# A change to a kernel

A Trainium2 kernel in raw Bass. Each change is traced through the code before it is run; then its result is given, and at the end why.

## The inputs

From the reference program:

~~~python
D_MODEL = 2048
BATCH = 1
SEQ = 256
DEPTH = 1
MLA_HEADS = 16
MLA_Q_RANK = 512
MLA_KV_RANK = 256
MLA_NOPE_DIM = 128
MLA_ROPE_DIM = 64
MLA_V_DIM = 128
ROPE_THETA = 10000.0
SWA_Q_HEADS = 32
SWA_KV_HEADS = 4
SWA_HEAD_DIM = 64
SWA_GROUP = SWA_Q_HEADS // SWA_KV_HEADS
WINDOW = 128
BLOCK = 128
REL_BUCKETS = 32
REL_MAX_DIST = 128
D_FF = 5632
CONV_WIDTH = 3
N_BRANCHES = 2
EPS = 1e-6
MLA_WIDTH = MLA_HEADS * MLA_V_DIM
SWA_WIDTH = SWA_Q_HEADS * SWA_HEAD_DIM
SWA_KV_WIDTH = SWA_KV_HEADS * SWA_HEAD_DIM
IN_SPLITS = (MLA_Q_RANK, MLA_KV_RANK, MLA_ROPE_DIM, SWA_WIDTH, SWA_KV_WIDTH, SWA_KV_WIDTH, N_BRANCHES * D_MODEL)
IN_COLS = MLA_Q_RANK + MLA_KV_RANK + MLA_ROPE_DIM + SWA_WIDTH + 2 * SWA_KV_WIDTH + N_BRANCHES * D_MODEL
HEAD_DIM = 128
GRID_W = 64
Q_BLOCK = 128
A_Q_HEADS = 8
A_KV_HEADS = 2
A_GROUP = A_Q_HEADS // A_KV_HEADS
B_HEADS = 8
WIN_ROWS_MAX = 8
WIN_COLS = 16
A_WIDTH = A_Q_HEADS * HEAD_DIM
B_WIDTH = B_HEADS * HEAD_DIM
D_FF_2 = 4 * D_MODEL
def setup_inputs(seed=0):
    out = dict(first_inputs(seed))
    for name, value in second_inputs(seed + 1).items():
        if name != "x":
            out[name + "_2"] = value
    return out
def setup_inputs(seed=0):
    import zlib
    import numpy as np
    out = dict(_drawn_inputs(seed))
    spreads = {}
    factors = {'ffn_conv_b': 8.0,
     'q_norm_2': 8.0,
     'k_norm_2': 8.0,
     'pre_ple_norm_2': 7.006,
     'post_ple_norm_2': 2.73,
     'rel_pos_bias_2': 6.293}
    for name, (base, spread) in spreads.items():
        noise = np.random.default_rng([zlib.crc32(name.encode()), seed]).standard_normal(out[name].shape)
        drawn = base * np.exp(spread * noise) if base else spread * noise
        out[name] = __import__('jax').numpy.asarray(drawn.astype(out[name].dtype))
    for name, factor in factors.items():
        out[name] = (out[name] * factor).astype(out[name].dtype)
    return out
~~~

## The kernel

This version passes the check below. Parts that the changes do not touch are left out, as marked.

~~~python
import math
from contextlib import ExitStack
import numpy as np
import concourse.bass as bass
from concourse import mybir
F32 = mybir.dt.float32
F32R = mybir.dt.float32r
ALU = mybir.AluOpType
ACT = mybir.ActivationFunctionType
AX_X = mybir.AxisListType.X
P = 128
SEQ = 256
TB = SEQ // P
D = 2048
KT = D // P
# ... lines 16 to 18 left out
H1A, H1B = 32, FF1 // P - 32
H2A = FF2 // P // 2
MLA_HEADS = 16
SWA_HEADS = 32
# ... lines 23 to 25 left out
COLS = 512
UNIT = 2048
# ... lines 28 to 33 left out
HEAD_SCALE = 1.0 / math.sqrt(128)
BAND = 3 * P
# ... lines 36 to 43 stand in the diff
_u = 0
for _n, (_c, _) in STAGES.items():
    UNIT0[_n] = _u
    _u += _c
UNITS = _u
# ... lines 49 to 59 stand in the diff
               ("dn2a", 4), ("dn2b", 4), ("proj", 4), ("gate", 4)):
    CHUNKS[_n] = _c
# ... lines 62 to 72 left out
N_SWA, N_MLA, N_A2, N_B2 = SWA_HEADS // 2, MLA_HEADS // 2, 4, 4
def attention_jobs(block):
# ... lines 75 to 80 stand in the diff
    units, group = STAGES[name]
    turns = units // group
    if turns > 1:
        with engine.Fori(0, turns) as i:
            for k in range(group):
                body(i, k)
    else:
        for k in range(units):
            body(0, k)
class Steps:
    def __init__(self, engine, sem):
        self.engine, self.sem, self.n, self.i, self.per, self.at = engine, sem, 0, 0, 0, 0
    def loop(self, i, per):
        self.i, self.per, self.at = i, per, 0
# ... lines 95 to 105 left out
def program(nc, stream, x, consts, params, post_gains, bucket_table, bucket_hot, rpb, p_t, out):
    with ExitStack() as ctx:
        base = (nc.sbuf_base + 63) // 64 * 64
        KB = 1024
        def at(name, kb, shape, dtype=F32):
            return nc.alloc_sbuf_tensor_at(name, shape, dtype, offset=base + int(kb * KB))
        def sem(name):
            return ctx.enter_context(nc.semaphore(name))
# ... lines 114 to 116 left out
        xt_hi = at("xt_hi", 64, [P, KT, SEQ], F32R)
        xt_lo = at("xt_lo", 80, [P, KT, SEQ], F32R)
        qs = at("qs", 96, [P, 16, TB, P])
        qn = at("qn", 112, [P, 16, TB, P])
# ... lines 121 to 131 left out
        pr1 = at("pr1", 174, [P, 3, 2, BAND])
# ... lines 133 to 140 stand in the diff
        res = at("res", 112, [P, TB, D])
        hid_hi = at("hid_hi", 128, [P, 32, SEQ], F32R)
        hid_lo = at("hid_lo", 160, [P, 32, SEQ], F32R)
        v2 = at("v2", 128, [P, TB, 1280])
        ka2 = at("ka2", 138, [P, 2, SEQ])
# ... lines 146 to 152 stand in the diff
        hn_a = at("hn_a", 177, [P, SEQ])
        hn_b = at("hn_b", 178, [P, SEQ])
        pr2 = at("pr2", 96, [P, 3, 2, 2, SEQ])
        pt2 = at("pt2", 180, [P, 2, 2, 2, SEQ])
# ... lines 157 to 164 left out
        squares_hid = at("squares_hid", 154, [P, TB, COLS])
        yg_xt = at("yg_xt", 64, [P, TB, D])
        yg_hid = at("yg_hid", 128, [P, TB, D])
        yg_gate = at("yg_gate", 160, [P, TB, D])
        gain_xt = at("gain_xt", 84, [P, D])
        gain_hid = at("gain_hid", 176, [P, D])
        conv = at("conv", 203.5, [P, SEQ])
# ... lines 172 to 178 stand in the diff
        sw_bias = at("sw_bias", 199.5, [P, 2, 2, SEQ])
# ... lines 180 to 182 left out
        ps = ctx.enter_context(nc.psum_tensor("ps", [P, 8, COLS], F32))
        band_dram = nc.dram_tensor("band_bias", (SWA_HEADS, BAND), F32, kind="Internal").ap()
# ... lines 185 to 202 left out
        hi_ready, lo_ready, weights_used = sem("hi_ready"), sem("lo_ready"), sem("weights_used")
        t_act, t_dve, c_act, c_dve = sem("t_act"), sem("t_dve"), sem("c_act"), sem("c_dve")
# ... lines 205 to 207 left out
        added, squared, meaned, rstd_ready, normed = (
            sem(n) for n in ("added", "squared", "meaned", "rstd_ready", "normed"))
# ... lines 210 to 215 left out
        kr_moved, kr_ready, kr_copied, ks_copied = (
            sem(n) for n in ("kr_moved", "kr_ready", "kr_copied", "ks_copied"))
        qr_swapped, qr_ready = sem("qr_swapped"), sem("qr_ready")
        bias_in, bias_masked = [sem("bias_in0"), sem("bias_in1")], sem("bias_masked")
        scored, minus_max, exp_done, denom_ready, p_normed, p_turned = (
# ... lines 221 to 228 stand in the diff
        pe_in, pe_hi_ready, pe_lo_ready, sig_ready, e_ready = (
            sem(n) for n in ("pe_in", "pe_hi_ready", "pe_lo_ready", "sig_ready", "e_ready"))
        out_done, y_squared = sem("out_done"), sem("y_squared")
        def flat(ap):
            return ap.rearrange("p a b -> p (a b)")
        def halves(ap):
            return ap.rearrange("p (a t) -> p a t", t=P)
        block = ctx.enter_context(nc.Block())
# ... lines 237 to 258 left out
        def _(pe):
# ... lines 260 to 275 left out
            def all_tiles_read(name):
                _, a, d = TILES[name]
                pe.wait_ge(t_act, a) if a else None
                pe.wait_ge(t_dve, d) if d else None
            def chunks_read(n):
                if n > 0:
# ... lines 282 to 287 stand in the diff
                    for j in range(2):
                        s = half_at(name, i, k, j)
                        wh = w_hi[:, s, :].rearrange("p (c n) -> p c n", n=P)
                        wl = w_lo[:, s, :].rearrange("p (c n) -> p c n", n=P)
                        hi, lo = acts(k)
                        for c in range(8):
                            kt = 8 * j + c
                            if name in AFTER_NORM and k == 0 and kt % 2 == 0:
                                xt_ready(kt + 2)
                            dst = ps[:, (t0 + k) % 4, 0:SEQ]
# ... lines 298 to 305 stand in the diff
                    ch, g = k // per_chunk, k % per_chunk
                    if g == 0 and (ch >= 1 or not isinstance(i, int)):
                        step = group // per_chunk
                        n = c0 + ch - 1
                        pe.wait_ge(c_act, i * step + n)
# ... lines 311 to 313 left out
                    for j in range(2):
                        s = half_at(name, i, k, j)
                        for c in range(2):
# ... lines 317 to 320 left out
                            for tb in range(TB):
                                dst = ps[:, 4 + 2 * ((c0 + ch) % 2) + tb, :]
                                last = three(dst, (hi, lo), (w_hi, w_lo),
# ... lines 324 to 331 stand in the diff
                counts["norm"] += 1
                all_tiles_read(tiles)
# ... lines 334 to 348 left out
            all_tiles_read("qs")
            t_stage("qs", xt, lambda i, k: tile_free("qs", i, k))
# ... lines 351 to 396 left out
            def narrow(name, hi, lo, first_kt, chunks=range(4)):
                for ch in chunks:
# ... lines 399 to 405 left out
                                         (slice(None), s, slice(kt * COLS, (kt + 1) * COLS)), kt == 0, kt == 1)
# ... lines 407 to 413 stand in the diff
                def scores(n):
                    kind, j = jobs[n]
                    g = g0 + n
                    if n >= 2 and jobs[n - 2][0] == "a2":
                        pe.wait_ge(exp_done, g - 1)
# ... lines 419 to 425 stand in the diff
                            last = mm(bank[:, SEQ:BAND], qs[half, j, 0, :], ks[half, j // 4, 0:P],
# ... lines 427 to 440 left out
                def turn(n):
# ... lines 442 to 444 left out
                        pe.wait_ge(pt_act, g)
# ... lines 446 to 452 stand in the diff
                            pe.transpose(bank[:, P:SEQ], pr[:, 0:P], ident)
# ... lines 454 to 461 left out
                def values(n):
# ... lines 463 to 467 left out
                    if g >= 2:
                        pe.wait_ge(o_act, g - 1)
# ... lines 470 to 476 stand in the diff
                                dst = ps[64 * h:64 * h + 64, 6 + g % 2, 0:SEQ]
# ... lines 478 to 492 left out
                for n in range(len(jobs) + 2):
                    if n + 1 < len(jobs):
                        scores(n + 1)
                    if n >= 2:
# ... lines 497 to 521 stand in the diff
            def ffn(up, down, per_chunk, per_tile):
                all_tiles_read(up)
                if per_tile == 2:
                    def free(i, k):
                        if k >= 4 or not isinstance(i, int):
                            pe.wait_ge(t_dve, i * 4 + (TILES[up][2] + k - 3))
                else:
                    def free(i, k):
                        if k >= 4 or not isinstance(i, int):
                            pe.wait_ge(hid_product, i * 4 + (HID0[up] + k - 3))
# ... lines 532 to 564 left out
            all_tiles_read("qk2")
            for k in range(26):
# ... lines 567 to 573 left out
                for j in range(2):
# ... lines 575 to 581 left out
                    last.then_inc(weights_used, 1)
                if 1 <= k <= 10:
# ... lines 584 to 596 stand in the diff
            pe.wait_ge(pe_lo_ready, 1)
# ... lines 598 to 603 left out
        def _(act):
# ... lines 605 to 614 left out
            def ahead(name, i, k):
                h = 2 * (UNIT0[name] + k) + LEAD
                step = 2 * STAGES[name][1]
                split_hi(h, i, step)
                split_hi(h + 1, i, step)
            def used(name, i, k, j=1):
                act.wait_ge(weights_used, i * (2 * STAGES[name][1]) + (2 * (UNIT0[name] + k) + j + 1))
# ... lines 622 to 632 left out
            def turned_hi(banks):
# ... lines 634 to 636 left out
                for kt in range(KT):
                    act.wait_ge(turned, 8 * e + 4 + kt // 4 + 1)
# ... lines 639 to 649 stand in the diff
                        for tb in range(TB):
                            ins = activation(junk[:, tb, :], y[:, tb, bass.ds(i * (bound * COLS) + ch * COLS, COLS)],
                                             ACT.Square, scale=D ** -0.5,
                                             accum_out=stat[:, bass.ds(i * bound + (tb * 5 + ch), 1)])
                        ins.then_inc(c_act, 1)
                stage_loop(nc.scalar, name, body)
# ... lines 656 to 706 left out
            for k in range(2):
                ahead("kvv", 0, k)
                for j in range(2):
                    ch = 2 * k + j
# ... lines 711 to 717 stand in the diff
                def exponentials(n):
# ... lines 719 to 728 left out
                    for h in range(2):
                        for blk in range(TB):
                            bias = nm[:, 4 * r + 2 * h + blk:4 * r + 2 * h + blk + 1]
                            total = rs[:, 4 * r + 2 * h + blk:4 * r + 2 * h + blk + 1]
                            if blockno == 1:
                                dst = pr1[:, g % 3, h, 0:SEQ] if blk else pr1[:, g % 3, h, SEQ:BAND]
# ... lines 735 to 741 stand in the diff
                                src, scale = dst, 1.0
                            last = activation(dst, src, ACT.Exp, bias=bias, scale=scale, accum_out=total)
                    last.then_inc(exp_done, 1)
                def turned_out(n):
# ... lines 746 to 748 left out
                        act.wait_ge(pv_done, g - 1)
# ... lines 750 to 762 stand in the diff
                        activation(qn[:, 2 * j:2 * j + 2, :, :].rearrange("p h a t -> p (h a t)"), src, ACT.Copy
                                   ).then_inc(o_act, 1)
                    elif kind == "a2":
                        activation(flat(xt_hi[:, 2 * j:2 * j + 2, :]), src, ACT.Copy).then_inc(o_act, 1)
# ... lines 767 to 769 left out
                for n in range(len(jobs) + 2):
                    if n >= 2:
                        turned_out(n - 2)
                    if n < len(jobs):
# ... lines 774 to 797 stand in the diff
# ... lines 798 to 801 left out
                def body(i, k):
                    ahead(name, i, k)
                    if k % 2:
                        n = i * 2 + (HID0[name] + k // 2 + 1)
                        act.wait_ge(conved, n)
                        activation(act_tmp[:, :], conv[:, :], ACT.Gelu_apprx_tanh).then_inc(activated, 1)
                        act.wait_ge(hid_product, n)
                        activation(hid_hi[:, bass.ds(i * 2 + k // 2, 1), :].rearrange("p a t -> p (a t)"),
                                   hid_f[:, :], ACT.Copy).then_inc(hid_hi_ready, 1)
# ... lines 811 to 813 left out
                def body(i, k):
                    ahead(name, i, k)
                    used(name, i, k)
                    n = HID0[name] + k
                    act.wait_ge(hid_product, i * 4 + n)
                    act.wait_ge(hid_hi_ready, i * 4 + n)
                    activation(act_tmp[:, :], ps[:, (TILES[name][0] + k) % 4, 0:SEQ], ACT.Relu).then_inc(t_act, 1)
                    act.wait_ge(t_act, i * 4 + (TILES[name][1] + k + 1))
                    activation(hid_hi[:, bass.ds(i * 4 + k, 1), :].rearrange("p a t -> p (a t)"),
                               act_tmp[:, :], ACT.Square).then_inc(hid_hi_ready, 1)
# ... lines 824 to 826 left out
                def body(i, k):
                    ahead(name, i, k)
                    if k % per_chunk == per_chunk - 1:
                        used(name, i, k)
                        act.wait_ge(c_dve, i * (STAGES[name][1] // per_chunk) + (CHUNKS[name] + k // per_chunk + 1))
                        act.sem_inc(c_act, 1)
# ... lines 833 to 847 left out
            for k in range(26):
# ... lines 849 to 864 left out
                if 1 <= k <= 10:
# ... lines 866 to 869 left out
# ... lines 870 to 877 stand in the diff
            relu_ffn("up2a")
# ... lines 879 to 916 left out
        def _(dve):
# ... lines 918 to 926 left out
            def ahead(name, i, k):
                h = 2 * (UNIT0[name] + k) + LEAD
                stp = 2 * STAGES[name][1]
                split_lo(h, i, stp)
                split_lo(h + 1, i, stp)
            def used(name, i, k, j=1):
                dve.wait_ge(weights_used, i * (2 * STAGES[name][1]) + (2 * (UNIT0[name] + k) + j + 1))
# ... lines 934 to 1013 left out
                    nc.vector.tensor_copy(dst, halves(ps[:, (TILES["qs"][0] + k) % 4, 0:SEQ])[:, :, ::-1]).then_inc(t_dve, 1)
# ... lines 1015 to 1053 left out
            for k in range(2):
                ahead("kvv", 0, k)
                for j in range(2):
                    ch = 2 * k + j
# ... lines 1058 to 1064 stand in the diff
                def maxima(n):
# ... lines 1066 to 1068 left out
                    dve.wait_ge(scored, g + 1)
# ... lines 1070 to 1087 stand in the diff
                        step(nc.vector.tensor_reduce(mm_, pr, AX_X, ALU.max))
                        ts(m, mm_, -1.0, None, ALU.mult).then_inc(minus_max, 1)
# ... lines 1090 to 1137 left out
                def turned_out(n):
                    g = g0 + n
# ... lines 1140 to 1152 stand in the diff
                           ALU.subtract).then_inc(o_dve, 1)
                    else:
                        dve.wait_ge(o_act, g + 1)
# ... lines 1156 to 1159 left out
                for n in range(len(jobs) + 3):
# ... lines 1161 to 1164 left out
                    if blockno == 2 and n >= 3:
# ... lines 1166 to 1201 stand in the diff
                        b = 4 + 2 * ((c0 + ch) % 2)
                        cols = bass.ds(i * (chunks * COLS) + ch * COLS, COLS)
                        if add:
                            tt(y[:, :, cols], ps[:, b:b + 2, :], y[:, :, cols], ALU.add).then_inc(c_dve, 1)
# ... lines 1206 to 1249 left out
                def body(i, k):
                    ahead(name, i, k)
                    used(name, i, k)
                    n = HID0[name] + k + 1
                    dve.wait_ge(t_act, i * 4 + (TILES[name][1] + k + 1))
                    dve.wait_ge(hid_lo_ready, i * 4 + (n - 1))
                    stt(out=hid_f[:, :], in0=ps[:, (TILES[name][0] + k) % 4, 0:SEQ], scalar=0.0, in1=act_tmp[:, :],
                        op0=ALU.max, op1=ALU.mult).then_inc(hid_product, 1)
                    dve.wait_ge(hid_product, i * 4 + n)
                    dve.wait_ge(hid_hi_ready, i * 4 + n)
                    at_ = bass.ds(i * 4 + k, 1)
                    tt(hid_lo[:, at_, :].rearrange("p a t -> p (a t)"), hid_f[:, :],
                       hid_hi[:, at_, :].rearrange("p a t -> p (a t)").bitcast(F32), ALU.subtract
                       ).then_inc(hid_lo_ready, 1)
# ... lines 1264 to 1280 left out
            for k in range(26):
# ... lines 1282 to 1288 left out
                if 1 <= k <= 10:
# ... lines 1290 to 1297 left out
                    tt(hn_a[:, :], hn_a[:, :], hn_b[:, :], ALU.add)
# ... lines 1299 to 1306 stand in the diff
            relu_ffn("up2a")
            take("dn2a", H2A // 4)
            relu_ffn("up2b")
            dve.wait_ge(c_dve, CHUNKS["dn2b"])
# ... lines 1311 to 1342 left out
        def _(pool):
            dma = nc.gpsimd.dma_start
            tt = nc.gpsimd.tensor_tensor
            dma(cst[:, :], consts).then_inc(consts_in, 16)
            dma(par[:, :], params).then_inc(params_in, 16)
            def load_gains(tile, norm, stage):
                pool.wait_ge(weights_used, 2 * UNIT0[stage] + 1)
                src = bass.AP(tensor=post_gains.tensor, offset=norm * D, ap=[[0, P], [1, D]])
                dma(tile[:, :], src).then_inc(post_in, 16)
            dma(table[0:BUCKETS, :], bucket_table).then_inc(table_in, 16)
            dma(hot[:, :], bucket_hot).then_inc(table_in, 16)
# ... lines 1354 to 1383 left out
            dma(res[:, :, :], x.rearrange("(t p) d -> p t d", p=P)).then_inc(res_in, 16)
            power()
            pre_powers()
            load_gains(gain_xt, 1, "dnB")
            power()
            pre_powers()
# ... lines 1390 to 1407 stand in the diff
            load_gains(gain_hid, 2, "wo2")
            power()
            pre_powers()
            load_gains(gain_xt, 3, "dn2b")
            power()
# ... lines 1413 to 1432 left out
    c0 = np.clip(col - 8, 0, 48)[:, None]
# ... lines 1434 to 1459 left out
def _stream(a):
    w = a["w_in"][0]
    cq, ckv, kr, q_s, k_s, v_s, g = np.split(w, np.cumsum([512, 256, 64, 2048, 256, 256]), axis=1)
# ... lines 1463 to 1469 stand in the diff
    pairs = np.stack([_t_units(up[:, :FF1]), _t_units(up[:, FF1:])], 1)
    down = a["ffn_w_down"][0]
    w2 = a["w_in_2"][0]
    qa, ka, va, qb, kb, vb = np.split(w2, np.cumsum([1024, 256, 256, 1024, 1024]), axis=1)
# ... lines 1474 to 1515 left out
~~~

## The check

Each version is built for the chip and then run in the instruction-level simulator with its race detector on. The run must end, and the outputs must be finite and agree with the reference within bounds. A version can fail by a data race, a semaphore race, a deadlock, NaN or inf, wrong values, a read of memory that it has not written, or a refusal by the build. The simulator fills memory that was never written with NaN and refuses most reads of bytes that still belong to an earlier tile.

## Change 1, to the kernel above

~~~diff
--- before.py
+++ after.py
@@ -36,8 +36,8 @@
 RPB_W = 31 + 2 * 48
 STAGES = {
     "cq": (8, 8), "k1": (3, 3), "qs": (16, 4), "qup": (6, 6), "kvk": (2, 2), "kvv": (2, 2),
-    "merge": (64, 4), "wout": (16, 8), "upA": (2 * H1A, 4), "dnA": (H1A, 16), "upB": (2 * H1B, 4),
-    "dnB": (H1B, H1B), "v2": (10, 10), "qk2": (26, 26), "wo2": (16, 8), "up2a": (H2A, 4),
+    "gate0": (2, 2), "merge": (56, 8), "mergeZ": (6, 6), "wout": (16, 8), "upA": (2 * H1A, 4), "dnA": (H1A, 16), "upB": (2 * H1B, 4),
+    "dnB": (H1B, H1B), "v2": (10, 10), "qk2": (26, 26), "wo2": (16, 16), "up2a": (H2A, 4),
     "dn2a": (H2A, 16), "up2b": (H2A, 4), "dn2b": (H2A, 16), "proj": (2, 2), "gate": (16, 16),
 }
 UNIT0 = {}
@@ -49,11 +49,18 @@
 TILES = {}
 _t = _a = _d = 0
 for _n, _c, _ca, _cd in (("k1", 3, 2, 1), ("qs", 16, 8, 8), ("qup", 24, 12, 12), ("kvk", 16, 8, 8),
-                         ("merge", 64, 32, 32), ("upA", 2 * H1A, 0, 2 * H1A), ("upB", 2 * H1B, 0, 2 * H1B),
+                         ("gate0", 2, 2, 0), ("merge", 56, 28, 28), ("mergeZ", 6, 2, 4), ("upA", 2 * H1A, 0, 2 * H1A), ("upB", 2 * H1B, 0, 2 * H1B),
                          ("qk2", 26, 18, 8), ("up2a", H2A, H2A, 0), ("up2b", H2A, H2A, 0)):
     TILES[_n] = (_t, _a, _d)
     _t, _a, _d = (_t + _c + 3) // 4 * 4, _a + _ca, _d + _cd
 TILES["end"] = (_t, _a, _d)
+MERGE = {
+    "gate0": [("gate", 0, 0), ("gate", 0, 1)],
+    "merge": [("gate", 1, 0), ("gate", 1, 1), ("out", 0, 1), ("out", 0, 0),
+              ("gate", 2, 0), ("gate", 2, 1), ("out", 1, 1), ("out", 1, 0)],
+    "mergeZ": [("gate", 1, 0), ("gate", 1, 1), ("out", 0, 1), ("out", 0, 0), ("out", 1, 1), ("out", 1, 0)],
+}
+MERGE_TILE0 = {"gate0": 0, "merge": 0, "mergeZ": 14}
 CHUNKS = {}
 _c = 0
 for _n, _k in (("cq", 2), ("kvv", 4), ("wout", 4), ("dnA", 4), ("dnB", 4), ("v2", 5), ("wo2", 4),
@@ -75,6 +82,9 @@
     if block == 1:
         return [("swa", j) for j in range(N_SWA)] + [("mla", j) for j in range(N_MLA)]
     return [("a2", j) for j in range(N_A2)] + [("b2", j) for j in range(N_B2)]
+def score_pair(block, g):
+    return 2 * (g % 2) if block == 1 else 6 - 2 * (g % 2)
+TURN_BANK, VALUE_BANK = {1: 4, 2: 0}, {1: 6, 2: 2}
 def score_reads(g):
     return g + 1 if g < N_SWA + N_MLA else g + 1 - N_A2
 def stage_loop(engine, name, body):
@@ -133,8 +143,8 @@
         pt1 = at("pt1", 183, [P, 2, 2, BAND])
         os_lo = at("os_lo", 96, [P, 16, SEQ], F32R)
         om_lo = at("om_lo", 112, [P, 16, SEQ], F32R)
-        om_hi = at("om_hi", 128, [P, 16, SEQ], F32R)
-        os_hi = at("os_hi", 144, [P, 16, SEQ], F32R)
+        os_hi = at("os_hi", 128, [P, 16, SEQ], F32R)
+        om_hi = at("om_hi", 144, [P, 16, SEQ], F32R)
         mg_hi = at("mg_hi", 160, [P, 16, SEQ], F32R)
         mg_lo = at("mg_lo", 176, [P, 16, SEQ], F32R)
         y = at("y", 96, [P, TB, D])
@@ -146,7 +156,7 @@
         qa2 = at("qa2", 140, [P, 8, TB, P])
         qb2 = at("qb2", 148, [P, 8, TB, P])
         kb2 = at("kb2", 156, [P, 8, SEQ])
-        nb_bias = at("nb_bias", 164, [P, 2, 2, 2, SEQ])
+        nb_bias = [at(f"nb_bias{j}", kb, [P, 2, 2, SEQ]) for j, kb in enumerate((164, 168, 188, 108))]
         hn_x = at("hn_x", 172, [P, 2, SEQ])
         hn_sq = at("hn_sq", 174, [P, 2, SEQ])
         hn_r = at("hn_r", 176, [P, SEQ])
@@ -172,7 +182,7 @@
         act_tmp = at("act_tmp", 204.5, [P, SEQ])
         hid_f = at("hid_f", 205.5, [P, SEQ])
         kr = at("kr", 203.5, [P, SEQ])
-        sg = at("sg", 203.5, [P, 2, SEQ])
+        sg = at("sg", 199.5, [P, 2, 2, SEQ])
         mg_f = at("mg_f", 205.5, [P, SEQ])
         rope_b = at("rope_b", 205.5, [P, SEQ])
         stat = at("stat", 206.5, [P, 104])
@@ -221,8 +231,9 @@
             sem(n) for n in ("scored", "minus_max", "exp_done", "denom_ready", "p_normed", "p_turned"))
         score_read, sink_exp = sem("score_read"), sem("sink_exp")
         pt_act, pt_dve, pv_done, o_act, o_dve = (sem(n) for n in ("pt_act", "pt_dve", "pv_done", "o_act", "o_dve"))
-        om_hi_ready, om_lo_ready, gate_sig, merged, mg_hi_ready, mg_lo_ready = (
-            sem(n) for n in ("om_hi_ready", "om_lo_ready", "gate_sig", "merged", "mg_hi_ready", "mg_lo_ready"))
+        os_hi_ready, os_lo_ready, om_hi_ready, om_lo_ready, merged, mg_hi_ready, mg_lo_ready = (
+            sem(n) for n in ("os_hi_ready", "os_lo_ready", "om_hi_ready", "om_lo_ready", "merged", "mg_hi_ready",
+                             "mg_lo_ready"))
         conved, activated, hid_product, hid_hi_ready, hid_lo_ready = (
             sem(n) for n in ("conved", "activated", "hid_product", "hid_hi_ready", "hid_lo_ready"))
         hn_scaled, hn_summed, hn_rooted, hn_done = (sem(n) for n in ("hn_scaled", "hn_summed", "hn_rooted", "hn_done"))
@@ -282,6 +293,8 @@
                     pe.wait_ge(c_act, n)
                     pe.wait_ge(c_dve, n)
             def t_stage(name, acts, free):
+                stage_loop(nc.tensor, name, t_body(name, acts, free))
+            def t_body(name, acts, free):
                 t0 = TILES[name][0]
                 def body(i, k):
                     free(i, k)
@@ -298,8 +311,11 @@
                             last = three(dst, (wh, wl), (hi, lo), (slice(None), c), (slice(None), kt),
                                          kt == 0, kt == KT - 1)
                         last.then_inc(weights_used, 1)
-                stage_loop(nc.tensor, name, body)
-            def n_stage(name, per_chunk, hi, lo, ready=None):
+                return body
+            def n_stage(name, per_chunk, hi, lo):
+                chunks_read(CHUNKS[name])
+                stage_loop(nc.tensor, name, n_body(name, per_chunk, hi, lo))
+            def n_body(name, per_chunk, hi, lo, ready=None):
                 c0 = CHUNKS[name]
                 group = STAGES[name][1]
                 def body(i, k):
@@ -324,8 +340,7 @@
                                              (slice(None), kt, slice(tb * P, (tb + 1) * P)), cols,
                                              kt == 0, kt == 4 * per_chunk - 1)
                         last.then_inc(weights_used, 1)
-                chunks_read(c0)
-                stage_loop(nc.tensor, name, body)
+                return body
             counts = {"norm": 0, "job": 0}
             def pre_norm(tiles, chunks, banks):
                 e = counts["norm"]
@@ -407,7 +422,7 @@
                     last.then_inc(weights_used, 1)
             pe.wait_ge(qr_ready, 8)
             narrow("kvv", ct_hi, ct_lo, 4)
-            def attend(blockno):
+            def attend(blockno, between):
                 jobs = attention_jobs(blockno)
                 g0 = counts["job"]
                 counts["job"] += len(jobs)
@@ -419,7 +434,7 @@
                     elif n >= 2:
                         pe.wait_ge(score_read, score_reads(g - 2))
                     for h in range(2):
-                        bank = ps[:, 2 * (g % 2) + h, :]
+                        bank = ps[:, score_pair(blockno, g) + h, :]
                         half = slice(64 * h, 64 * h + 64)
                         if kind == "swa":
                             mm(bank[:, 0:SEQ], qs[half, j, 1, :], ks[half, j // 4, :], start=True, stop=True)
@@ -446,7 +461,7 @@
                     if blockno == 2 and n >= 1:
                         pe.wait_ge(pt_dve, n)
                     for h in range(2):
-                        bank = ps[:, 4 + h, :]
+                        bank = ps[:, TURN_BANK[blockno] + h, :]
                         if blockno == 1:
                             pr = pr1[:, g % 3, h, :]
                             pe.transpose(bank[:, 0:P], pr[:, SEQ:BAND], ident)
@@ -470,7 +485,7 @@
                     if blockno == 2 and n >= 2:
                         pe.wait_ge(o_dve, n - 1)
                     for h in range(2):
-                        dst = ps[:, 6 + g % 2, h * SEQ:(h + 1) * SEQ]
+                        dst = ps[:, VALUE_BANK[blockno] + g % 2, h * SEQ:(h + 1) * SEQ]
                         if blockno == 1:
                             pt = pt1[:, g % 2, h, :]
                             if kind == "swa":
@@ -497,25 +512,37 @@
                         values(n - 2)
                     if 1 <= n <= len(jobs):
                         turn(n - 1)
-            all_tiles_read("merge")
+                    for work in between.get(n - len(jobs) + 1, ()):
+                        work()
+            def merge(name):
+                _, ta, td = TILES[name]
+                ahead_of = {kind: [sum(u[0] == kind for u in MERGE[name][:k]) for k in range(len(MERGE[name]))]
+                            for kind in ("gate", "out")}
+                operands = [(om_hi, om_lo), (os_hi, os_lo)]
+                def free(i, k):
+                    kind, _, branch = MERGE[name][k]
+                    if name == "gate0":
+                        pe.wait_ge(score_read, N_SWA + N_MLA - 1)
+                    elif kind == "gate":
+                        pe.wait_ge(t_act, i * 4 + (ta + ahead_of["gate"][k] - 1))
+                    else:
+                        if name == "mergeZ" and k >= 4:
+                            pe.wait_ge(t_act, ta + k - 3)
+                        elif td + ahead_of["out"][k] > 1 or not isinstance(i, int):
+                            n = td + ahead_of["out"][k] - 1
+                            pe.wait_ge(t_dve, i * 4 + n)
+                        pe.wait_ge(om_lo_ready if branch == 0 else os_lo_ready, 4)
+                return t_body(name, lambda k: (xt_hi, xt_lo) if MERGE[name][k][0] == "gate"
+                              else operands[MERGE[name][k][2]], free)
+            all_tiles_read("gate0")
             chunks_read(6)
             pe.wait_ge(kr_copied, 16)
             pe.wait_ge(ks_copied, 32)
-            attend(1)
+            gate0 = merge("gate0")
+            attend(1, {0: [lambda: gate0(0, 0)], 1: [lambda: gate0(0, 1)]})
             pe.wait_ge(score_read, N_SWA + N_MLA)
-            _, ta, td = TILES["merge"]
-            def merge_free(i, k):
-                if k == 0:
-                    pe.wait_ge(t_act, i * 2 + (ta - 1))
-                elif k == 1:
-                    pe.wait_ge(t_act, i * 2 + ta)
-                elif k == 2:
-                    pe.wait_ge(t_dve, i * 2 + (td - 1))
-                    pe.wait_ge(om_lo_ready, 8)
-                else:
-                    pe.wait_ge(t_dve, i * 2 + td)
-            operands = [(xt_hi, xt_lo), (xt_hi, xt_lo), (om_hi, om_lo), (os_hi, os_lo)]
-            t_stage("merge", lambda k: operands[k], merge_free)
+            for name in ("merge", "mergeZ"):
+                stage_loop(nc.tensor, name, merge(name))
             pe.wait_ge(o_act, N_SWA + N_MLA)
             pe.wait_ge(mg_lo_ready, 16)
             n_stage("wout", 4, mg_hi, mg_lo)
@@ -584,13 +611,19 @@
                     head_sums(k - 1)
             all_tiles_read("up2a")
             pe.wait_ge(hn_done, 10)
-            attend(2)
             jobs = N_SWA + N_MLA + N_A2 + N_B2
-            pe.wait_ge(o_act, jobs)
-            pe.wait_ge(o_dve, N_A2 + N_B2)
-            pe.wait_ge(score_read, score_reads(jobs - 1))
-            pe.wait_ge(exp_done, jobs)
-            n_stage("wo2", 4, xt_hi, xt_lo)
+            def heads_ready(i, k):
+                if k < 4:
+                    pe.wait_ge(o_act, N_SWA + N_MLA + 2 * k + 2)
+                    pe.wait_ge(o_dve, 2 * k + 2)
+                if k == 0:
+                    pe.wait_ge(score_read, score_reads(jobs - 2))
+                if k == 4:
+                    pe.wait_ge(score_read, score_reads(jobs - 1))
+            wo2 = n_body("wo2", 4, xt_hi, xt_lo, heads_ready)
+            attend(2, {0: [lambda: wo2(0, 0)], 1: [lambda: wo2(0, 1)]})
+            for k in range(2, STAGES["wo2"][0]):
+                wo2(0, k)
             pre_norm("up2a", CHUNKS["dn2a"], BANKS_T)
             ffn("up2a", "dn2a", H2A // 4, 1)
             ffn("up2b", "dn2b", H2A // 4, 1)
@@ -639,11 +672,12 @@
                     c = G_PRE + e * KT + kt
                     activation(xt_hi[:, kt, :], ps[:, banks[kt // 2], (kt % 2) * SEQ:(kt % 2 + 1) * SEQ], ACT.Copy,
                                scale=par[:, c:c + 1]).then_inc(xt_hi_ready, 1)
-            def chunk_squares(name, per_chunk, junk):
+            def chunk_squares(name, per_chunk, junk, begun=0):
                 c0 = CHUNKS[name]
                 bound = STAGES[name][1] // per_chunk
                 def body(i, k):
-                    ahead(name, i, k)
+                    if k >= begun:
+                        ahead(name, i, k)
                     if k % per_chunk == per_chunk - 1:
                         ch = k // per_chunk
                         act.wait_ge(c_dve, i * bound + (c0 + ch + 1))
@@ -711,7 +745,7 @@
                     used("kvv", 0, k, j)
                     activation(v1[:, 0, ch * COLS:(ch + 1) * COLS], ps[:, 4 + 2 * ((CHUNKS["kvv"] + ch) % 2), :],
                                ACT.Copy).then_inc(c_act, 1)
-            def attend(blockno):
+            def attend(blockno, between):
                 jobs = attention_jobs(blockno)
                 g0 = counts["job"]
                 counts["job"] += len(jobs)
@@ -735,7 +769,7 @@
                             else:
                                 dst = pr2[:, g % 3, h, blk, :]
                             if kind == "a2":
-                                src, scale = ps[:, 2 * r + h, blk * SEQ:(blk + 1) * SEQ], HEAD_SCALE
+                                src, scale = ps[:, score_pair(blockno, g) + h, blk * SEQ:(blk + 1) * SEQ], HEAD_SCALE
                                 if h == 0 and blk == 0:
                                     act.wait_ge(p_turned, g - 2)
                             else:
@@ -750,13 +784,13 @@
                     if blockno == 1:
                         activation(pt1[:, g % 2, :, :], ps[:, 4:6, 0:BAND], ACT.Copy).then_inc(pt_act, 1)
                     else:
-                        activation(pt2[:, g % 2, 0, :, :].rearrange("p a b -> p (a b)"), ps[:, 4, :], ACT.Copy
+                        activation(pt2[:, g % 2, 0, :, :].rearrange("p a b -> p (a b)"), ps[:, 0, :], ACT.Copy
                                    ).then_inc(pt_act, 1)
                 def outputs(n):
                     kind, j = jobs[n]
                     g = g0 + n
                     act.wait_ge(pv_done, g + 1)
-                    src = ps[:, 6 + g % 2, :]
+                    src = ps[:, VALUE_BANK[blockno] + g % 2, :]
                     if kind == "swa":
                         activation(qs[:, j, :, ::-1], halves(src[:, 0:SEQ]), ACT.Copy).then_inc(o_act, 1)
                     elif kind == "mla":
@@ -774,24 +808,42 @@
                         exponentials(n)
                     if n >= 2:
                         outputs(n - 2)
-            attend(1)
+                    for work in between.get(n - len(jobs) + 1, ()):
+                        work()
+            def outputs_hi(src, dst, q, done):
+                activation(flat(dst[:, 4 * q:4 * q + 4, :]),
+                           src[:, 4 * q:4 * q + 4, :, :].rearrange("p a b c -> p (a b c)"), ACT.Copy).then_inc(done, 1)
+            def os_hi_part(qq):
+                act.wait_ge(scored, N_SWA + N_MLA)
+                act.wait_ge(o_act, N_SWA)
+                for q in qq:
+                    outputs_hi(qs, os_hi, q, os_hi_ready)
+            def merge(name):
+                _, ta, td = TILES[name]
+                def body(i, k):
+                    ahead(name, i, k)
+                    kind, place, branch = MERGE[name][k]
+                    tile = MERGE_TILE0[name] + place
+                    if kind == "gate":
+                        used(name, i, k)
+                        if tile >= 2:
+                            act.wait_ge(merged, i * 2 + (tile - 1))
+                        activation(sg[:, place % 2, branch, :], ps[:, (TILES[name][0] + k) % 4, 0:SEQ], ACT.Sigmoid
+                                   ).then_inc(t_act, 1)
+                    elif branch == 0:
+                        act.wait_ge(merged, i * 2 + (tile + 1))
+                        dst = mg_hi[:, tile:tile + 1, :] if isinstance(i, int) else mg_hi[:, bass.ds(i * 2 + tile, 1), :]
+                        activation(dst.rearrange("p a t -> p (a t)"), mg_f[:, :], ACT.Copy).then_inc(mg_hi_ready, 1)
+                return body
+            gate0 = merge("gate0")
+            attend(1, {0: [lambda: os_hi_part((0, 1)), lambda: gate0(0, 0)],
+                       1: [lambda: os_hi_part((2, 3)), lambda: gate0(0, 1)]})
             act.wait_ge(o_act, N_SWA + N_MLA)
             act.wait_ge(pv_done, N_SWA + N_MLA)
             for q in range(4):
-                for src, dst in ((qn, om_hi), (qs, os_hi)):
-                    activation(flat(dst[:, 4 * q:4 * q + 4, :]),
-                               src[:, 4 * q:4 * q + 4, :, :].rearrange("p a b c -> p (a b c)"), ACT.Copy
-                               ).then_inc(om_hi_ready, 1)
-            def merge(i, k):
-                ahead("merge", i, k)
-                if k < 2:
-                    used("merge", i, k)
-                    activation(sg[:, k, :], ps[:, (TILES["merge"][0] + k) % 4, 0:SEQ], ACT.Sigmoid).then_inc(t_act, 1)
-                if k == 3:
-                    act.wait_ge(merged, i + 1)
-                    activation(mg_hi[:, bass.ds(i, 1), :].rearrange("p a t -> p (a t)"), mg_f[:, :], ACT.Copy
-                               ).then_inc(mg_hi_ready, 1)
-            stage_loop(nc.scalar, "merge", merge)
+                outputs_hi(qn, om_hi, q, om_hi_ready)
+            for name in ("merge", "mergeZ"):
+                stage_loop(nc.scalar, name, merge(name))
             chunk_squares("wout", 4, squares_hid)
             counts["post"] += 1
             row_squares()
@@ -870,8 +922,8 @@
                     activation(hn_r[:, :], ps[:, 4 + n % 4, 0:SEQ], ACT.Sqrt, scale=1.0 / P, bias=eps_col
                                ).then_inc(hn_rooted, 1)
             act.wait_ge(weights_used, 2 * UNIT0["wo2"])
-            attend(2)
-            chunk_squares("wo2", 4, squares_hid)
+            attend(2, {0: [lambda: ahead("wo2", 0, 0)], 1: [lambda: ahead("wo2", 0, 1)]})
+            chunk_squares("wo2", 4, squares_hid, begun=2)
             counts["post"] += 1
             row_squares()
             turned_hi(BANKS_T)
@@ -1058,7 +1110,7 @@
                     used("kvv", 0, k, j)
                     nc.vector.tensor_copy(v1[:, 1, ch * COLS:(ch + 1) * COLS],
                                           ps[:, 5 + 2 * ((CHUNKS["kvv"] + ch) % 2), :]).then_inc(c_dve, 1)
-            def attend(blockno):
+            def attend(blockno, between):
                 jobs = attention_jobs(blockno)
                 g0 = counts["job"]
                 counts["job"] += len(jobs)
@@ -1070,18 +1122,18 @@
                     m = nm[:, 4 * r:4 * r + 4]
                     if kind == "a2":
                         mm_ = mx[:, 6 * r:6 * r + 4]
-                        step(nc.vector.tensor_reduce(mm_, ps[:, 2 * r:2 * r + 2, :].rearrange("p h (b k) -> p h b k", k=SEQ),
+                        step(nc.vector.tensor_reduce(mm_, ps[:, score_pair(2, g):score_pair(2, g) + 2, :].rearrange("p h (b k) -> p h b k", k=SEQ),
                                                      AX_X, ALU.max))
                         ts(m, mm_, -HEAD_SCALE, None, ALU.mult).then_inc(minus_max, 1)
                         return
                     if g >= 3:
                         dve.wait_ge(p_turned, g - 2)
-                    banks = ps[:, 2 * r:2 * r + 2, :]
+                    banks = ps[:, score_pair(blockno, g):score_pair(blockno, g) + 2, :]
                     if kind == "b2":
                         dve.wait_ge(bias_masked, j + 1)
                         pr = pr2[:, g % 3, :, :, :].rearrange("p h b k -> p (h b) k")
                         stt(out=pr2[:, g % 3, :, :, :].rearrange("p h b k -> p h (b k)"), in0=banks, scalar=HEAD_SCALE,
-                            in1=nb_bias[:, j % 2, :, :, :].rearrange("p h b k -> p h (b k)"),
+                            in1=nb_bias[j].rearrange("p h b k -> p h (b k)"),
                             op0=ALU.mult, op1=ALU.add).then_inc(score_read, 1)
                         dve.wait_ge(score_read, score_reads(g))
                         mm_ = mx[:, 6 * r:6 * r + 4]
@@ -1140,13 +1192,13 @@
                     dve.wait_ge(p_turned, g + 1)
                     if g >= 2:
                         dve.wait_ge(pv_done, g - 1)
-                    nc.vector.tensor_copy(pt2[:, g % 2, 1, :, :].rearrange("p a b -> p (a b)"), ps[:, 5, :]
+                    nc.vector.tensor_copy(pt2[:, g % 2, 1, :, :].rearrange("p a b -> p (a b)"), ps[:, 1, :]
                                           ).then_inc(pt_dve, 1)
                 def outputs(n):
                     kind, j = jobs[n]
                     g = g0 + n
                     dve.wait_ge(pv_done, g + 1)
-                    src = ps[:, 6 + g % 2, :]
+                    src = ps[:, VALUE_BANK[blockno] + g % 2, :]
                     if kind == "a2":
                         dve.wait_ge(o_act, g + 1)
                         tt(flat(xt_lo[:, 2 * j:2 * j + 2, :]), src, flat(xt_hi[:, 2 * j:2 * j + 2, :]).bitcast(F32),
@@ -1166,36 +1218,55 @@
                         outputs(n - 3)
                     if 1 <= n <= len(jobs):
                         denominators(n - 1)
-            attend(1)
+                    for work in between.get(n - len(jobs) + 1, ()):
+                        work()
+            def outputs_lo(src, hi, lo, hi_done, done, q):
+                dve.wait_ge(hi_done, q + 1)
+                tt(flat(lo[:, 4 * q:4 * q + 4, :]), src[:, 4 * q:4 * q + 4, :, :].rearrange("p a b c -> p (a b c)"),
+                   flat(hi[:, 4 * q:4 * q + 4, :]).bitcast(F32), ALU.subtract).then_inc(done, 1)
+            def os_lo_part(qq):
+                for q in qq:
+                    outputs_lo(qs, os_hi, os_lo, os_hi_ready, os_lo_ready, q)
+            attend(1, {1: [lambda: ahead("gate0", 0, 0), lambda: os_lo_part((0, 1)), lambda: os_lo_part((2, 3)),
+                           lambda: ahead("gate0", 0, 1)]})
             for q in range(4):
-                for c, (src, hi, lo) in enumerate(((qn, om_hi, om_lo), (qs, os_hi, os_lo))):
-                    dve.wait_ge(om_hi_ready, 2 * q + c + 1)
-                    tt(flat(lo[:, 4 * q:4 * q + 4, :]), src[:, 4 * q:4 * q + 4, :, :].rearrange("p a b c -> p (a b c)"),
-                       flat(hi[:, 4 * q:4 * q + 4, :]).bitcast(F32), ALU.subtract).then_inc(om_lo_ready, 1)
-            _, ta, td = TILES["merge"]
-            def merge(i, k):
-                ahead("merge", i, k)
-                if k >= 2:
-                    used("merge", i, k)
-                    dve.wait_ge(t_act, i * 2 + (ta + k - 1))
-                    tt(sg[:, k - 2, :], ps[:, (TILES["merge"][0] + k) % 4, 0:SEQ], sg[:, k - 2, :], ALU.mult
-                       ).then_inc(t_dve, 1)
-                if k == 3:
-                    dve.wait_ge(t_dve, i * 2 + (td + 2))
-                    tt(mg_f[:, :], sg[:, 0, :], sg[:, 1, :], ALU.add).then_inc(merged, 1)
-                    dve.wait_ge(merged, i + 1)
-                    dve.wait_ge(mg_hi_ready, i + 1)
-                    tt(mg_lo[:, bass.ds(i, 1), :].rearrange("p a t -> p (a t)"), mg_f[:, :],
-                       mg_hi[:, bass.ds(i, 1), :].rearrange("p a t -> p (a t)").bitcast(F32), ALU.subtract
+                outputs_lo(qn, om_hi, om_lo, om_hi_ready, om_lo_ready, q)
+            def merge(name):
+                _, ta, td = TILES[name]
+                outs = [sum(u[0] == "out" for u in MERGE[name][:k]) for k in range(len(MERGE[name]))]
+                def body(i, k):
+                    ahead(name, i, k)
+                    kind, place, branch = MERGE[name][k]
+                    tile = MERGE_TILE0[name] + place
+                    if kind == "gate":
+                        return
+                    used(name, i, k)
+                    dve.wait_ge(t_act, i * 4 + (TILES["gate0"][1] + 2 * tile + 2))
+                    g = sg[:, place % 2, branch, :]
+                    tt(g, ps[:, (TILES[name][0] + k) % 4, 0:SEQ], g, ALU.mult).then_inc(t_dve, 1)
+                    if branch:
+                        return
+                    dve.wait_ge(t_dve, i * 4 + (td + outs[k] + 1))
+                    if isinstance(i, int) or tile:
+                        dve.wait_ge(mg_lo_ready, i * 2 + tile)
+                    tt(mg_f[:, :], sg[:, place % 2, 0, :], sg[:, place % 2, 1, :], ALU.add).then_inc(merged, 1)
+                    dve.wait_ge(merged, i * 2 + (tile + 1))
+                    dve.wait_ge(mg_hi_ready, i * 2 + (tile + 1))
+                    at_ = bass.ds(i * 2 + tile, 1)
+                    tt(mg_lo[:, at_, :].rearrange("p a t -> p (a t)"), mg_f[:, :],
+                       mg_hi[:, at_, :].rearrange("p a t -> p (a t)").bitcast(F32), ALU.subtract
                        ).then_inc(mg_lo_ready, 1)
-            stage_loop(nc.vector, "merge", merge)
-            def take(name, per_chunk, add=False, yg=None, gain=None):
+                return body
+            for name in ("merge", "mergeZ"):
+                stage_loop(nc.vector, name, merge(name))
+            def take(name, per_chunk, add=False, yg=None, gain=None, begun=0):
                 c0 = CHUNKS[name]
                 chunks = STAGES[name][1] // per_chunk
                 if yg is not None:
                     dve.wait_ge(post_in, 16 * (counts["post"] + 1))
                 def body(i, k):
-                    ahead(name, i, k)
+                    if k >= begun:
+                        ahead(name, i, k)
                     if k % per_chunk == per_chunk - 1:
                         ch = k // per_chunk
                         used(name, i, k)
@@ -1299,8 +1370,8 @@
                     step(nc.vector.reciprocal(hn_r[:, :], hn_r[:, :]))
                     dst = ka2[:, n, :] if n < 2 else qa2[:, n - 2, :, :].rearrange("p a t -> p (a t)")
                     tt(dst, hn_a[:, :], hn_r[:, :], ALU.mult).then_inc(hn_done, 1)
-            attend(2)
-            take("wo2", 4, yg=yg_hid, gain=gain_hid)
+            attend(2, {0: [lambda: ahead("wo2", 0, 0)], 1: [lambda: ahead("wo2", 0, 1)]})
+            take("wo2", 4, yg=yg_hid, gain=gain_hid, begun=2)
             dve.wait_ge(c_act, CHUNKS["wo2"] + 4)
             post_norm(yg_hid)
             turned_lo(BANKS_T, pre_norm())
@@ -1390,18 +1461,16 @@
             pool.wait_ge(weights_used, 2 * UNIT0["v2"])
             nb = cst[:, C_NB:C_NB + 64]
             for j in range(N_B2):
-                if j >= 2:
-                    pool.wait_ge(minus_max, N_SWA + N_MLA + N_A2 + j - 1)
                 for h in range(2):
                     for blk in range(TB):
                         for r in range(2):
                             head = 2 * j + h
                             off = (head * 15 + 7 - (2 * blk + 1 - r)) * RPB_W
                             src = bass.AP(tensor=rpb.tensor, offset=off, ap=[[1, 64], [RPB_W, 4], [1, 64]])
-                            dma(nb_bias[64 * r:64 * r + 64, j % 2, h, blk, :].rearrange("p (a b) -> p a b", b=64),
+                            dma(nb_bias[j][64 * r:64 * r + 64, h, blk, :].rearrange("p (a b) -> p a b", b=64),
                                 src).then_inc(bias_in[j % 2], 16)
                 pool.wait_ge(bias_in[j % 2], 16 * (N_SWA + 8 * (j // 2 + 1)))
-                v = nb_bias[:, j % 2, :, :, :].rearrange("p h b (a k) -> p (h b a) k", k=64)
+                v = nb_bias[j].rearrange("p h b (a k) -> p (h b a) k", k=64)
                 m = nb.rearrange("p (a k) -> p a k", a=1).broadcast_to([P, 16, 64])
                 tt(v, v, m, ALU.add).then_inc(bias_masked, 1)
             dma(pe_t[:, :, :], p_t).then_inc(pe_in, 16)
@@ -1463,7 +1532,10 @@
     kr_sw = np.concatenate([kr[:, 32:], kr[:, :32]], 1)
     g = _t_units(g)
     om, os_ = _t_units(a["w_o_mla"][0]), _t_units(a["w_o_swa"][0])
-    merge = np.stack([g[:16], g[16:], om, os_], 1).reshape(64, P, UNIT)
+    gates, outs = (g[:16], g[16:]), (om, os_)
+    order = [(kind, MERGE_TILE0[name] + turn * 2 + place, branch) for name in ("gate0", "merge", "mergeZ")
+             for turn in range(STAGES[name][0] // STAGES[name][1]) for kind, place, branch in MERGE[name]]
+    merge = np.stack([(gates if kind == "gate" else outs)[branch][tile] for kind, tile, branch in order])
     qu = a["mla_w_q_up"][0].reshape(512, 16, 192)
     kvu = a["mla_w_kv_up"][0].reshape(256, 16, 256)
     up = a["ffn_w_up"][0]
~~~

### Trace

1. Hunks in order.
- STAGES, TILES, MERGE: merge (64 units) becomes gate0 2, merge 56 in groups of 8, mergeZ 6. wo2's group goes from 8 to 16.
- `score_pair`, `TURN_BANK`, `VALUE_BANK`: block 2 scores move to banks 4-7, turns to 0,1, values to 2,3.
- SBUF: `os_hi` and `om_hi` swap (128, 144). `nb_bias` becomes four 4 KiB tiles at 164, 168, 188, 108. `sg` moves to 199.5 with 4 KiB.
- Semaphores: `gate_sig` goes; `os_hi_ready` and `os_lo_ready` come.
- PE: `t_body` and `n_body` return bodies. `attend` takes `between`. gate0 and wo2 units 0,1 run inside `attend`.
- ACT and DVE: matching merge bodies, `begun=2`, split os/om conversions, new banks.
- Pool: the `minus_max` wait goes; bias tiles are indexed by j.
- Host: the merge weights are reordered.

2. Do the tile counts stay consistent? k1, qs, qup and kvk leave t=60, a=30, d=29. So gate0 is (60,30,29), merge (64,32,29), mergeZ (120,60,57), upA (128,62,61). The totals a=62, d=61 equal the old 30+32 and 29+32. Units: 2+56+6=64. The host order follows the same lists: gate tiles 0, then 1..14, then 15; out tiles 0..13, then 14,15. This agrees.

3. Merge banks on PE. Each turn uses banks 0,1 (gates), 2,3 (outs), twice.
- Turn 0, k=0 waits `t_act` 31, the read of gate0's bank 0; k=4 waits 33, the read of this turn's k=0.
- Turn 1, k=0 waits 35, the read of turn 0's k=4.
- Turn 1, k=2 waits `t_dve` 4+28=32, the third out of turn 0, which used bank 2.
- mergeZ k=0 waits 59 and k=2 waits 56, the last reads of those banks in turn 6.
- mergeZ k=4,5 reuse banks 0,1 and wait `t_act` 61,62, the two gates of tile 15.

Each wait names the right reader.

4. `sg` at 199.5 covers exactly `sw_bias` (both 4 KiB). Could a bias still be wanted when gate0's sigmoid writes there? PE's gate0 has `pe.wait_ge(score_read, N_SWA + N_MLA - 1)`, that is 23, past all 16 swa jobs. ACT then waits through `used`. The order runs DVE, PE, ACT. Reuse of a `sg` half is held by `act.wait_ge(merged, i * 2 + (tile - 1))`: tile 2 waits merged 1, when tile 0 has been summed. Closed.

5. Early os conversion: ACT at n=23 waits `scored` 24 and `o_act` 16, so PE has finished with `qs` as a score operand and the swa outputs are in place. DVE's `os_lo` overwrites `qs` element for element after `os_hi_ready`. What lies at 128 to 144 in block 1 is in left-out lines, so the swap's target cannot be confirmed there.

6. `mg_f` reuse: DVE waits `mg_lo_ready` for the preceding tile and `t_dve` for both products before the sum. ACT copies after `merged`; DVE subtracts after `mg_hi_ready`. For tile 0: t_dve ≥ 29+1+1 = 31, the second out. No gap.

7. Block 2 banks with early wo2. CHUNKS["wo2"]=23, so chunk 0 takes banks 6,7 and chunk 1 takes 4,5. Job 30 scores in 6,7 and job 31 in 4,5. `heads_ready(0)` waits `score_reads(30)`=27 and k=4 waits 28. Unit k<4 reads xt tiles 4k to 4k+3, from jobs 2k and 2k+1, and waits `o_act` 24+2k+2. The banks and operands of wo2 itself are ordered.

8. What else keyed itself to wo2's start as meaning that attention had ended? Pool has `load_gains(gain_hid, 2, "wo2")`, whose wait is only `pool.wait_ge(weights_used, 2 * UNIT0[stage] + 1)`, the first half of wo2 unit 0. It then starts a DMA into `gain_hid`, at 176, [P,2048] float32 = 8 KiB, so 176 to 184. `pt2` is at 180, [P,2,2,2,256], 8 KiB, so 180 to 188. The overlap 180 to 184 is exactly `pt2[:, 0]`, the slot of even g.

9. When does that semaphore rise now? Block 2 has 8 jobs, g=24..31. PE's loop gives key `n - 8 + 1`.
- n=7: scores(8) absent, values(5), turn(6), then `wo2(0, 0)`.
- n=8: values(6), turn(7), `wo2(0, 1)`.
- n=9: values(7).

Job 6 is g=30, even. Its turned probabilities are copied by ACT with `activation(pt2[:, g % 2, 0, :, :]...` and by DVE into `pt2[:, g % 2, 1, ...]`, and values(6) reads them on PE after wo2 unit 0. In the old order all of attend(2) preceded wo2 on PE, so the increment implied that these reads were over.

10. Does anything else hold the DMA back? wo2 unit 0 waits `o_act` 26, `o_dve` 2 and `score_read` 27, none of which concerns pt2 of job 30. Pool's preceding bias loop lost its `minus_max` wait; its `bias_masked` work and the `pe_t` DMA do not wait for values(6). So after the first half of unit 0 the DMA may write 180 to 184 while ACT and DVE fill `pt2[:, 0]`, and before PE's values(6) reads it. No wait links the DMA to `pv_done` 31. The Trainium skill's page on DMA says that the completion semaphore and waits are the ordering available; here neither side waits for the other.

11. Remaining places. `nb_bias[3]` at 108 lies just past `pr2` (96 to 108) and inside `y` (96 to 112); Pool's earlier `power()` and `pre_powers()` for dnB come first, but their waits are left out. chunk_squares with bound 4 gives the same `stat` columns, tb*5+ch. `begun=2` matches the two `ahead` calls made in `attend`. `n_stage` loses its `ready` argument; the printed callers do not use it.

12. Weighing: merge counts, banks and `sg` hold. The gain load into 176 to 184 is unordered against the writes and reads of `pt2[:, 0]` for job 30, on every schedule. A race detector should meet that before any value comparison; wrong values in the late heads would be the next symptom. The forecast is a data race.

Verdict before the run: it fails with a data race (chance of passing: 6 in 100).

### Result

The version failed with a data race.

~~~text
RaceCondition: Single-core race (core 0)
WRITE(nb_bias3_87) without proper synchronization with prior op READ(y_75) which is PE instruction #10794, but this WRITE is only synchronized with PE instructions through #10769. The current op is SDMA packets on SWDGE queue 0 (qPoolDynamic) engines 0,1,2,3,4,5,6,7,8,9,10,11,12,13,14,15 (#68 on engine 0).
Prior Instruction I-4439 :  PE Matmult wait:S[normed]>=23 out=[dt.float32@ps_set+128:[[4096, 128], [1, 128]]] in=[dt.float32@cst_100_set:[[1600, 128], [1, 128]], dt.float32@y_75_set+3072:[[4096, 128], [1, 128]]] start_tensor_calc=True stop_tensor_calc=True is_transpose=True tile_size=(128, 128) tile_position=(0, 0) 
Current Instruction I-15136 :  PL DMACopy out=[dt.float32@nb_bias3_87_set:[[1024, 64], [64, 4], [1, 64]]] in=[dt.float32@in_rpb_set+12192:[[1, 64], [127, 4], [1, 64]]] queue=qPoolDynamic mode=Copy oob_is_err=True cce_op=AluOpType.bypass single_packet=False ant_dge_precooked=False  update:S[bias_in1]+=16
  F
~~~

## Trying a fix

The message gives the write as Pool's DMA into `nb_bias3`, and the unordered prior read as PE instruction #10794, a transpose of `y` that waits `normed` 23; Pool is ordered only through PE #10769. Change 1 set it off by placing `nb_bias[3]` at 108 to 112, inside `y` (96 to 112), and dropping the `minus_max` wait. The remaining wait, `2 * UNIT0["v2"]`, ends with dnB's last half, while the pre-norm transposes of `y` likely stand between that and v2. Pool must wait for v2's first half, which PE signals after them; only `y` is affected, so 108 can stay. The same slip stands at `gain_hid` (176 to 184) over `pt2[:, 0]` (180 to 184): `wo2(0, 0)` precedes `values(6)`. A `pv_done` wait of 32 before `pe_t` and the gains orders both loads after attention.

~~~diff
--- before.py
+++ after.py
@@ -1459,5 +1459,5 @@
             power()
             pre_powers()
-            pool.wait_ge(weights_used, 2 * UNIT0["v2"])
+            pool.wait_ge(weights_used, 2 * UNIT0["v2"] + 1)
             nb = cst[:, C_NB:C_NB + 64]
             for j in range(N_B2):
@@ -1474,4 +1474,5 @@
                 m = nb.rearrange("p (a k) -> p a k", a=1).broadcast_to([P, 16, 64])
                 tt(v, v, m, ALU.add).then_inc(bias_masked, 1)
+            pool.wait_ge(pv_done, N_SWA + N_MLA + N_A2 + N_B2)
             dma(pe_t[:, :, :], p_t).then_inc(pe_in, 16)
             load_gains(gain_hid, 2, "wo2")
~~~

The first half of v2 follows the transposes of `y` in PE order, and Pool's `power()` and `pre_powers()` for that norm precede the wait, so it should not deadlock. `pv_done` ends at 16 + 8 + 4 + 4 = 32, after every read of `pt2`; DVE wants the wo2 gains only after its `attend(2)`. The risk left is a second fault in the early wo2 units or in left-out lines, which the first race hid. A pass is more likely than not. Chance of passing: 80 in 100.

The patched version passed the check.

The run confirms both added waits together, though not on a chip; neither was tested alone, and no run reported the `gain_hid` overlap. The fault is cured. Of the printed tensors, `qs` and `os_lo` also cover 108 to 112, but both were finished with by the end of merge. The place of the transposes rests on left-out lines; the message shows only that one of them, PE #10794, comes after the last PE instruction that the old wait covered, #10769. The `pv_done` wait also holds `pe_t`, unproven as needed, and job 30 needs only 31, not 32.

## Why change 1 failed

The rule comes from the message: a write must be synchronized with another engine's prior reads of its bytes. Before the change, `nb_bias` at 164 to 172 met only `hid_lo` among the printed tiles then live, and dnB's last half proved that read. The PSUM page says matmuls complete in program order, so a half after the transposes covers them. Before the patch nothing held the bias DMA back until that transpose had read `y`, so a chip could transpose bias data as activations; that was not run on a chip.

The trace in hindsight. The outcome was reached by another cause than the reported one. Steps 8 to 10 decided it with `gain_hid` over `pt2[:, 0]`. Recounted, that gap holds: key 0 runs at n=7, and values(6) follows `wo2(0, 0)`. The patched version closes it with the `pv_done` wait for 32. No run reported it.

Step 11 found the true overlap, "inside `y` (96 to 112)", and dropped it on left-out waits, although the `2 * UNIT0["v2"]` wait was printed. Step 12 then ranked the gain load first; the message names the bias DMA, which Pool issues earlier.

The counts in steps 2, 3, 7 and 9 recompute. Steps 4 and 6 overstate two waits. In the looped `merge` stage, `if tile >= 2` skips the `merged` wait for the first gate pair of each turn, where ACT's `merged` wait at the end of the turn before holds. `if isinstance(i, int) or tile` skips the `mg_lo_ready` wait for the first tile of each turn, and the passing run reported no race there. Step 5 rested on left-out lines; the patched version leaves the `os_hi`/`om_hi` swap as it was.

To carry over. When a buffer grows into new address ranges, list every tensor at those bytes and ask whether the producer's existing wait covers that tensor's last reader, not just the reader of the old range. A wait on the previous stage's weights does not cover the next stage's pre-norm reads where these follow that stage's last half in PE order.
